# A change to a kernel

A Trainium2 kernel in Tile. Each change is traced through the code before it is run; then its result is given, and at the end why.

## The inputs

From the reference program:

~~~python
D_MODEL = 1024
BATCH = 1
SEQ = 512
DEPTH = 2
CTX_LEN = 256
GRID_W = 64
HEAD_DIM = 64
N_HEADS_A = 8
N_KV_A = 2
N_HEADS_B = 8
N_KV_B = 2
WINDOW = 128
BLOCK = 128
D_FF = -(-8 * D_MODEL // (3 * 256)) * 256
ROPE_THETA = 10000.0
NORM_EPS = 1e-6
NEG_INF = -1e30
Q_A = N_HEADS_A * HEAD_DIM
KV_A = N_KV_A * HEAD_DIM
Q_B = N_HEADS_B * HEAD_DIM
KV_B = N_KV_B * HEAD_DIM
IN_SIZES = (Q_A, KV_A, KV_A, Q_B, KV_B, KV_B, D_MODEL, D_MODEL)
IN_COLS = Q_A + 2 * KV_A + Q_B + 2 * KV_B + 2 * D_MODEL
ROPE_BASE = 10000.0
RW_HEADS = 4
RW_HEAD_DIM = 64
RW_DIM = RW_HEADS * RW_HEAD_DIM
RW_DECAY_RANK = 32
RW_A_RANK = 32
RW_V_RANK = 32
RW_GATE_RANK = 64
RW_GN_EPS = 64e-5
RW_IN = 3 * RW_DIM + RW_DECAY_RANK + RW_A_RANK + RW_GATE_RANK
RET_HEADS = 4
RET_HEAD_DIM = 64
RET_DIM = RET_HEADS * RET_HEAD_DIM
RET_CHUNK = 128
RET_IN = 4 * RET_DIM
MLA_HEADS = 8
MLA_NOPE = 64
MLA_ROPE = 32
MLA_V = 64
MLA_Q_RANK = 384
MLA_KV_RANK = 256
MLA_DIM = MLA_HEADS * MLA_V
ATTN_BLOCK = 128
def setup_inputs(seed=0):
    out = dict(first_inputs(seed))
    for name, value in second_inputs(seed + 1).items():
        if name != "x":
            out[name + "_2"] = value
    return out
def setup_inputs(seed=0):
    import zlib
    import numpy as np
    out = dict(_drawn_inputs(seed))
    spreads = {}
    factors = {'b_ada': 2.802,
     'norm1_g': 8.0,
     'norm2_g': 4.044,
     'q_norm_g': 8.0,
     'k_norm_g': 8.0,
     'sink_a': 8.0,
     'rw_w2_2': 3.706,
     'rw_a0_2': 3.879,
     'rw_k_k_2': 3.875,
     'rw_gn_w_2': 2.873,
     'rw_gn_b_2': 8.0,
     'rw_v0_2': 200.0,
     'mla_q_norm_2': 7.486,
     'mla_kv_norm_2': 4.463,
     'rw_v1_2': 8.0,
     'rw_v2_2': 8.0}
    for name, (base, spread) in spreads.items():
        noise = np.random.default_rng([zlib.crc32(name.encode()), seed]).standard_normal(out[name].shape)
        drawn = base * np.exp(spread * noise) if base else spread * noise
        out[name] = jnp.asarray(drawn.astype(out[name].dtype))
    for name, factor in factors.items():
        out[name] = (out[name] * factor).astype(out[name].dtype)
    return out
~~~

## The kernel

This version passes the check below. Parts that the changes do not touch are left out, as marked.

~~~python
import itertools
import math
from contextlib import ExitStack
import numpy as np
import concourse.bass as bass
import concourse.tile as tile
from concourse import mybir
F32 = mybir.dt.float32
F32R = mybir.dt.float32r
BF16 = mybir.dt.bfloat16
I32 = mybir.dt.int32
AF = mybir.ActivationFunctionType
ALU = mybir.AluOpType
AX = mybir.AxisListType
PSUM = bass.MemoryType.PSUM
DRAM = bass.MemoryType.DRAM
T = 512
# ... lines 18 to 23 left out
TM_BUFS, QS_BUFS, RAW_BUFS, W_BUFS = 5, 3, 2, 3
# ... lines 25 to 27 left out
BASE = 8
# ... lines 29 to 39 left out
class Kern:
    def __init__(self, tc, d, out, ctx, V):
# ... lines 42 to 46 left out
        self.const = E(tc.tile_pool(name="const", bufs=1))
# ... lines 48 to 83 left out
    def bank(self, tag="b"):
        pool, n = self.banks[tag]
        return self.t(pool, [128, 1024 if tag.isupper() else 512], F32, tag, n)
    def t(self, pool, shape, dt=F32, tag="t", bufs=None):
        self.uid += 1
        return pool.tile(shape, dt, tag=tag, name=f"{tag}_{self.uid}", bufs=bufs)
    def one(self, pool, shape, dt=F32, name="o"):
# ... lines 91 to 97 left out
    def feat(self, pool, kt, keys, dt=F32, name="f"):
        return {k: [self.one(pool, [128, SEGN[k]], dt, name) for _ in range(kt)] for k in keys}
    def load_w(self, ap, pool=None):
        nc = self.nc
        kt = ap.shape[1]
# ... lines 103 to 115 left out
    def mm(self, out, l, r, start, stop):
        self.nc.tensor.matmul(out, l, r, start=start, stop=stop)
# ... lines 118 to 120 left out
        for _ in self.proj_steps(chunks, H, seg, ps):
# ... lines 122 to 169 left out
        for _ in range(3):
# ... lines 171 to 194 left out
    def silu_c(self, sp):
        nc, d, c = self.nc, self.d, self.const
        self.mod = [c.tile([128, 6, KD, 2], F32, name=f"mod{l}") for l in range(2)]
        row = self.one(sp, [4, 512], F32, "crow")
# ... lines 199 to 206 left out
        for i in range(4):
            ps, part = self.bank("p"), slice(512 * i, 512 * i + 512)
# ... lines 209 to 214 left out
    def start(self, sp, X, H):
# ... lines 216 to 218 left out
        def scaled(s, tag):
            nb = s.n // 128
            st, bc = self.bank(tag)[:, :nb], self.bank(tag)[:, :s.n]
# ... lines 222 to 248 left out
        A = self.one(self.const, [128, 2, KD], F32, "A")
# ... lines 250 to 252 left out
        W, ps = {}, {}
# ... lines 254 to 273 left out
        cs = []
        sums = [self.bank("g"), self.bank("g")]
# ... lines 276 to 296 left out
        for k in range(KD):
# ... lines 298 to 305 left out
            nc.vector.scalar_tensor_tensor(A[:, :, k], m[:, 1, k], b1[:, k:k + 1], self.vec[:, g0 + k:g0 + k + 1].to_broadcast([128, 2]),
                                           op0=ALU.add, op1=ALU.mult)
            split(LAT, k)
            for j, o in enumerate(W):
# ... lines 310 to 313 left out
        def context(values):
            norm = scaled(CTX, "g")
            for _ in range(3):
# ... lines 317 to 323 left out
    def ada_tile(self, l, w, k, raw, junk):
# ... lines 325 to 331 left out
        if k == KD - 1:
            b0 = self.V[f"b_ada{l}"] + w * KD
            nv = 1 if l == 1 and w >= 2 else 2
            nc.vector.tensor_tensor(m[:, w, :, :nv], m[:, w, :, :nv],
                                    self.vec[:, b0:b0 + KD].unsqueeze(2).to_broadcast([128, KD, nv]), op=ALU.add)
    def ada_some(self, n):
        nc, d = self.nc, self.d
        for _ in range(min(n, len(self.ada_todo))):
# ... lines 340 to 344 left out
    def mod_cols(self, l, which):
        nc, m = self.nc, self.mod[l]
        g0 = self.V["norm1" if which == 0 else "norm2"] + l * KD
        A = []
        for v in range(1 if l == 1 and which else 2):
            a = self.one(self.const, [128, KD], F32, "A")
            nc.vector.scalar_tensor_tensor(a, m[:, 3 * which + 1, :, v], 1.0, self.vec[:, g0:g0 + KD], op0=ALU.add, op1=ALU.mult)
            A.append(a)
        return A, m[:, 3 * which]
# ... lines 354 to 359 left out
    def rope(self, ps, tab, out, g=None):
# ... lines 361 to 371 left out
    def head_sums(self, st, sq):
        for b in range(sq.shape[1] // 128):
            self.mm(st[:, b, 0:2], sq[:, 128 * b:128 * b + 128], self.bones, True, True)
# ... lines 375 to 382 left out
    def normalised(self, pool, y, sums, nb, rd, out, q):
        nc = self.nc
        ps = self.bank("t")[:2 * nb, :128]
# ... lines 386 to 388 left out
        nc.scalar.copy(rc, ps)
# ... lines 390 to 392 left out
        for z in range(2):
            q.dma_start(out=bc[64 * z:64 * z + 64], in_=rd[z:z + 1].to_broadcast([64, nb, 128]))
# ... lines 395 to 398 left out
    def transposed(self, P, blocks, hi, lo, dst):
        nc = self.nc
        i = 0
        while i < len(blocks):
            left = len(blocks) - i
            most = (left + 1) // 2 if left > 4 else left
            grp = blocks[i:i + 1]
            while len(grp) < most and blocks[i + len(grp)][1] == grp[-1][1] + 1:
                grp.append(blocks[i + len(grp)])
            n = len(grp)
            ps = self.bank("t")
            for m, (c, _) in enumerate(grp):
                self.turn(ps[:, 128 * m:128 * m + 128], P[:, c:c + 128])
            src = ps[:, :128 * n].rearrange("p (a b) -> p a b", b=128)
            h, o = dst(hi, grp[0][1], n), dst(lo, grp[0][1], n)
            nc.scalar.copy(h, src)
            nc.vector.tensor_tensor(o, src, h.bitcast(F32), op=ALU.subtract)
            i += n
    def pv_out(self, ps, y, r0, n):
        nc, y = self.nc, y[r0:r0 + 64]
        nc.scalar.copy(y, ps[64:128, :n])
        nc.vector.tensor_tensor(y, ps[0:64, :n], y, op=ALU.add)
    def attention(self, l, br, pool, qd, kst, V, keep, rq, segs, B):
# ... lines 422 to 427 left out
        lag = PLAG[l]["AB".index(br)]
        steps = [[] for _ in range(sum(lag) + 1)]
        for h in range(8):
# ... lines 431 to 440 left out
            for pair in range(2):
                uses = {kb: [] for kb in range(6)}
                for ii in range(2):
                    i = 2 * pair + ii
                    S = self.bank("S")
                    Q = qs[:, 128 * i:128 * i + 128]
                    if br == "A":
# ... lines 448 to 454 left out
                    if br == "A" and i > 0:
                        masks.append((c0, self.mge))
                    if br == "A" and i < 3:
# ... lines 458 to 460 left out
                    for m, (cc, mk) in enumerate(masks):
# ... lines 462 to 467 left out
                    if br == "A":
# ... lines 469 to 471 left out
                    blocks = [(c0 + 128 * (kb - kb0), kb) for kb in range(kb0, kb1 + 1)] + [(512, 4), (640, 5)]
                    for _, kb in blocks:
                        uses[kb].append(ii)
                    def turned(P=P, blocks=blocks, ii=ii, pair=pair, out=out):
                        if ii == 0:
                            out[pair] = [self.t(pool, [128, 6, 256], F32R, "pt", B["pt"]) for _ in range(2)]
                        self.transposed(P, blocks, *out[pair], lambda t, kb, cnt: t[:, kb:kb + cnt, 128 * ii:128 * ii + 128])
                    steps[lag[0]].append(turned)
                    self.advance(steps)
                def values(pair=pair, uses=uses, h=h, a=a, kv=kv, yt=yt, out=out):
# ... lines 482 to 485 left out
                    for n_, kb in enumerate(order):
# ... lines 487 to 493 left out
            if CTX in segs:
                S = self.bank("S")
                for ii in range(2):
# ... lines 497 to 499 left out
                    if br == "A":
# ... lines 501 to 506 left out
                    if br == "A":
# ... lines 508 to 510 left out
                    def turned(P=P, ii=ii, out=out):
                        if ii == 0:
                            out[2] = [self.t(pool, [128, 6, 256], F32R, "pt", B["pt"]) for _ in range(2)]
# ... lines 514 to 531 left out
        for _ in self.fin:
# ... lines 533 to 539 left out
    def qk_tile(self, l, br, j, st, pool, H, segs, tabs, ptags, w=None, first=None, between=None):
        nc, V = self.nc, self.V
        w = w or self.ahead and self.ahead.pop(0) or self.load_w(self.d[f"wqk{l}"][(0 if br == "A" else 5) + j])
        t = self.t(pool, [128, 768], F32, "k", 2)
        g = None if br == "A" else V["k_norm" if j == 4 else "q_norm"] + 2 * l
        for s in segs:
# ... lines 546 to 553 left out
            if not ptags:
                cp = self.tm(s.n)
                nc.scalar.copy(cp, ps)
                ps = cp
            if br == "B":
                sq = self.t(pool, [128, 512], F32, "sq", 2)[:, :s.n]
                nc.scalar.activation(sq, ps, AF.Square)
                self.pend.append((sq, st[:, (o + s.off) // 128:(o + s.off + s.n) // 128]))
# ... lines 562 to 575 left out
            elif br == "A":
                nc.scalar.copy(dst, ps)
# ... lines 578 to 580 left out
    def mean_squares(self):
        sq, st = self.pend.pop(0)
        pst = self.bank("l")[:, :sq.shape[1] // 64].rearrange("p (b c) -> p b c", c=2)
        self.head_sums(pst, sq)
        self.nc.vector.tensor_scalar(st, pst, 1.0 / 64, EPS, op0=ALU.mult, op1=ALU.add)
    def k_proj(self, l, br, pool, sp, H, segs, tabs, ptags, B, w=None, first=None, between=None):
        nc = self.nc
        st = self.sml(12).rearrange("p (b c) -> p b c", c=2) if br == "B" else None
        k = yield from self.qk_tile(l, br, 4, st, sp, H, segs, tabs, ptags, w, first, between)
        if br == "B":
            while self.pend:
                self.mean_squares()
            r = self.rsqrt(st.rearrange("p b c -> p (b c)"), 12)
            for o, n in ((0, T), (T, C)):
                bc = self.bank("l")[:, :n]
                for b in range(n // 128):
                    for hh in range(2):
                        c = 2 * (o // 128 + b) + hh
                        self.mm(bc[64 * hh:64 * hh + 64, 128 * b:128 * b + 128], r[:, c:c + 1].to_broadcast([128, 64]),
# ... lines 600 to 605 left out
        for j in range(2):
            st = self.t(pool, [128, 2, 768], F32R, "kst", B["kst"])
            for z, src in enumerate((hi, lo)):
                for y in range(2):
                    nc.sync.dma_start(out=st[64 * y:64 * y + 64, z].bitcast(F32), in_=src[64 * j:64 * j + 64].bitcast(F32))
            out.append(st)
        return out
    def q_proj(self, l, br, pool, sp, H, segs, tabs, qd, ptags, norm=None, ws=None, first=None):
# ... lines 614 to 616 left out
        if br == "B":
            st = self.one(pool, [128, nb, 8], F32, "stB")
        for j in range(4):
            q = yield from self.qk_tile(l, br, j, st[:, :, 2 * j:2 * j + 2] if br == "B" else None, sp, H, segs, tabs, ptags,
# ... lines 621 to 624 left out
            if br == "A":
# ... lines 626 to 628 left out
            else:
                nc.scalar.copy(hi, q)
# ... lines 631 to 635 left out
            if l == 0 and br == "A":
                self.ada_some(1)
        if br == "A":
# ... lines 639 to 641 left out
        r = self.rsqrt(st.rearrange("p b c -> p (b c)"), nb * 8)
# ... lines 643 to 645 left out
    def tok_proj(self, ps, ws, H, s, b):
        i = 0
        for c in range(2):
            hi = ws[c][0].rearrange("p (a b) n -> p a (b n)", b=2)
            lo = ws[c][1].rearrange("p (a b) n -> p a (b n)", b=2)
            for kk in range(4):
                kt = 4 * c + kk
                xh, xl = (X[s][kt][:, 128 * b:128 * b + 128] for X in H)
# ... lines 654 to 657 left out
    def v_proj(self, l, pool, H, tag="t"):
# ... lines 659 to 661 left out
        for tb in range(6):
# ... lines 663 to 667 left out
            src = ps.rearrange("p (h d) -> p h d", d=64)
            nc.scalar.copy(v[:, :, 0:64], src)
            nc.vector.tensor_tensor(v[:, :, 64:128], src, v[:, :, 0:64].bitcast(F32), op=ALU.subtract)
            Vt.append(v)
        return Vt
    def gates(self, l, sp, H, segs, keep):
        nc = self.nc
        tot = keep.shape[3]
        for n in range(KD):
            for g in range(2):
                w = self.load_w(self.d[f"wg{l}"][n, g])
                st = self.t(sp, [128, 768], F32, "qs", QS_BUFS) if l == 0 else self.t(sp, [128, tot], F32, "gst", 3)
                big = None if self.filling else self.bank("S")
                for s in segs:
# ... lines 682 to 684 left out
                    nc.scalar.activation(st[:, o:o + s.n], ps, AF.Tanh, scale=0.5)
                nc.sync.dma_start(out=keep[n, g], in_=st)
# ... lines 687 to 719 left out
    def residual(self, wd, nkt, a, x, gcol, plan, done, norm=None, pre=None):
        nc = self.nc
        es = ExitStack()
        for ns, segs in plan:
# ... lines 724 to 731 left out
            for i, s in enumerate(segs):
                late = sum(n < KD - W_BUFS for n in ns) if i and len(ns) > 1 else 0
                for j, n in enumerate(ns[late:] + ns[:late]):
# ... lines 735 to 756 left out
    def ffn(self, wgu, wd, H, x, gcol, segs, start, last, parts, done, ada=0, scales=None, norm=None, after=None, pre=None, angles=False):
# ... lines 758 to 760 left out
        for pi, nf in enumerate(parts):
            with ExitStack() as es:
# ... lines 763 to 766 left out
                if pi == 0:
                    todo = start + todo[1 + max((f for f, _ in start), default=-1):]
                for i, (f, sg) in enumerate(todo):
# ... lines 770 to 811 left out
    def block1(self):
# ... lines 813 to 815 left out
        for l in range(2):
# ... lines 817 to 819 left out
            B = dict(kst=3 + l, pt=4, P=3, qst=2, yt=2)
            es_a, es_ps, es_p = (ExitStack() for _ in range(3))
# ... lines 822 to 828 left out
            tabs = [self.one(sp, [128, T], F32, "rope") for _ in range(2)]
# ... lines 830 to 834 left out
            if l == 0:
                self.psum(es_s, p=5, g=3)
                pre = self.pool(es_s, "pre", "right")
                with ExitStack() as es:
                    qs = [self.t(sp, [128, 768], F32, "qs", QS_BUFS) for _ in range(3)]
# ... lines 840 to 845 left out
                kA = self.run(self.k_proj(0, "A", kq, sp, H, segs, tabs, True, B, W[4], first[4], context(gen)))
                self.run(self.q_proj(0, "A", None, sp, H, segs, tabs, qd[0], True, None, W, first))
# ... lines 848 to 850 left out
            if l == 1:
                norm = self.mod_norm(X, accs, CTX, A, sh, H, "l", "t")
                self.run(self.q_proj(l, "A", None, sp, H, segs, tabs, qd[0], True, norm))
                kA = self.run(self.k_proj(l, "A", kp, sp, H, [LAT, CTX], tabs, True, B))
# ... lines 855 to 871 left out
            self.attention(l, "A", ap, qd[0], kA, VA, y[0], None, segs, B)
# ... lines 873 to 886 left out
            if l == 0:
# ... lines 888 to 891 left out
                X["ctx"] = [self.one(xcp, [128, C], F32, "xc") for _ in range(KD)]
# ... lines 893 to 897 left out
                for h in H:
                    h["ctx"] = [self.one(hp, [128, C], F32R, "hc") for _ in range(KD)]
# ... lines 900 to 914 left out
            A, sh = self.mod_cols(l, 1)
            self.residual(lambda n, k0, kn: d[f"wo{l}"][n][:, k0:k0 + kn], KD, H, X, self.gate_cols(l, 0),
                          self.plan(segs, [s0, s1], 5), done, self.mod_norm(X, accs, s0, A, sh, H, "b", "b"),
                          lambda: self.ahead.extend(self.load_w(d[f"wgu{l}"][0, i]) for i in range(2)))
            norm = self.mod_norm(X, accs, s1, A, sh, H, "b", "b")
            start = [(0, [s0]), (1, [s0, s1]), (0, [s1])]
            gt = lambda: self.gate_cols(l, 1)
            if l == 0:
                def after():
                    nonlocal A, sh
                    A, sh = self.mod_cols(1, 0)
                    return self.mod_norm(X, accs, LAT, A, sh, H, "b", "b")
# ... lines 927 to 960 left out
    def spread(self, r, tag, out):
        ps = self.bank(tag)
        self.spread_into(r, ps)
        self.nc.scalar.copy(out, ps)
    def spread_into(self, r, ps):
        for b in range(r.shape[1]):
            self.mm(ps[:, 128 * b:128 * b + 128], r[:, b:b + 1].to_broadcast([128, 128]), self.ident, True, True)
    def token_sums(self, accs, tag):
        st = self.bank(tag)
        for i, acc in enumerate(accs):
            for b in range(4):
                self.mm(st[:, 4 * i + b:4 * i + b + 1], acc[:, 128 * b:128 * b + 128], self.ones, True, True)
        return st
# ... lines 974 to 978 left out
    def angle_tables(self, pool, wk):
# ... lines 980 to 982 left out
        nc.sync.dma_start(out=pi_, in_=d["positions"].to_broadcast([128, T]))
# ... lines 984 to 1014 left out
        sn, cs = parts[1], rem
        nc.scalar.activation(cs, r, AF.Abs)
        nc.scalar.activation(sn, r, AF.Sin)
        h = self.vec[:, V + 1:V + 2]
        nc.scalar.activation(cs, cs, AF.Sin, bias=h, scale=-1.0)
        res = []
        for rows, n in ((0, 64), (64, 32)):
            tabs = []
            for src in (cs, sn):
                t = self.one(pool, [128, T], F32, "tab")
                for o in range(0, 128, n):
                    nc.sync.dma_start(out=t[o:o + n], in_=src[rows:rows + n])
# ... lines 1027 to 1029 left out
    def head_rstd(self, sqs, scale, eps, tag, floor=None):
        nc = self.nc
        n = len(sqs)
        pst = self.bank(tag)[:, :8 * n].rearrange("p (j b c) -> p j b c", b=4, c=2)
        for j, sq in enumerate(sqs):
            self.head_sums(pst[:, j], sq)
        v = self.sml(8 * n)
        flat = pst.rearrange("p j b c -> p (j b c)")
# ... lines 1038 to 1043 left out
        for j in range(n):
            ps = self.bank(tag)
            for b in range(4):
                for h in range(2):
                    c = 8 * j + 2 * b + h
                    self.mm(ps[64 * h:64 * h + 64, 128 * b:128 * b + 128], r[:, c:c + 1].to_broadcast([128, 64]), self.ident, True, True)
# ... lines 1050 to 1053 left out
        ps = self.bank(tag or next(self.lb))
# ... lines 1055 to 1071 left out
    def rwkv(self, l, pool, r, k, v, mis, mix, vf, C2):
        nc, V, vec = self.nc, self.V, self.vec
        col = lambda nm, j: vec[:, V[nm] + 2 * l + j:V[nm] + 2 * l + j + 1]
        S = lambda: self.t(pool, [128, T + 1], F32, "s", 8)[:, :T]
        rw2 = C2["rw2"][l]
# ... lines 1077 to 1096 left out
        else:
            ps = self.bank("r")
            for j in range(2):
                self.mm(ps[0:32], C2["v1"][:, j], v[j], j == 0, j == 1)
            lr = S()
            nc.scalar.copy(lr[0:32], ps[0:32])
            hv = self.one(pool, [128, 2], F32, "hv")
            nc.vector.tensor_scalar(hv, vec[:, V["rw_v0"]:V["rw_v0"] + 2], 0.5, None, op0=ALU.mult)
            for j in range(2):
# ... lines 1106 to 1108 left out
                self.mm(ps, C2["v2"][:, 128 * j:128 * j + 128], lr[0:32], True, True)
# ... lines 1110 to 1114 left out
        return [lambda j=j: self.rwkv_pair(l, j, pool, S, col, half, rw2, r[j], k[j], v[j], kkn[j], mis, mix[j], C2) for j in range(2)]
    def rwkv_pair(self, l, j, pool, S, col, half, rw2, r, k, v, kkn, mis, mix, C2):
        nc = self.nc
        v4 = lambda t: t.rearrange("p (u t) -> p u t", t=128)
        v8 = lambda t: t.rearrange("p (c t) -> p c t", t=64)
        js = slice(128 * j, 128 * j + 128)
        hs = [slice(0, 64), slice(64, 128)]
        us = [slice(128 * u, 128 * u + 128) for u in range(4)]
        hu = [(h, u) for u in range(4) for h in range(2)]
        R = lambda: self.bank("r")
        ps = R()
        self.mm(ps, rw2[0:32, js], mis[0:32], True, True)
        lw = S()
        nc.scalar.activation(lw, ps, AF.Tanh, bias=half[:, j:j + 1], scale=0.5)
        nc.vector.tensor_scalar(lw, lw, 1.0, -0.5 * math.exp(-0.5), op0=ALU.add, op1=ALU.mult)
        ps = R()
        self.mm(ps, rw2[32:64, js], mis[32:64], True, True)
        a = S()
        nc.scalar.activation(a, ps, AF.Tanh, bias=half[:, 2 + j:3 + j], scale=0.5)
        nc.vector.tensor_scalar(a, a, 0.5, 0.5, op0=ALU.mult, op1=ALU.add)
        L = S()
        nc.vector.tensor_tensor_scan(L, C2["reset"], lw, 0.0, op0=ALU.mult, op1=ALU.add)
        D = S()
        nc.vector.tensor_tensor(v8(D), v8(L), v8(L)[:, :, 31:32].to_broadcast([128, 8, 64]), op=ALU.subtract)
        Es = self.t(pool, [128, 8], F32, "Es", 2)
        nc.vector.tensor_tensor(Es[:, 0:7], v8(D)[:, 0:7, 63], v8(L)[:, 1:8, 31], op=ALU.add)
        nc.scalar.activation(Es[:, 0:7], Es[:, 0:7], AF.Exp)
        nc.vector.tensor_tensor(lw, D, lw, op=ALU.subtract)
        nc.scalar.activation(lw, lw, AF.Exp)
        nc.scalar.activation(L, D, AF.Exp)
        nc.scalar.activation(D, D, AF.Exp, scale=-1.0)
        e0, e1, em = lw, L, D
        km = S()
        nc.vector.tensor_scalar(km, a, -1.0, col("rw_k_a", j), op0=ALU.add, op1=ALU.mult)
        nc.vector.scalar_tensor_tensor(km, km, 1.0, k, op0=ALU.add, op1=ALU.mult)
        ZR = self.t(pool, [128, 4, 2, 128], F32, "zr", 1)
        nc.vector.scalar_tensor_tensor(ZR[:, :, 0], v4(kkn), -1.0, v4(e0), op0=ALU.mult, op1=ALU.mult)
        nc.gpsimd.tensor_tensor(ZR[:, :, 1], v4(r), v4(e1), op=ALU.mult)
        bt, kt = S(), S()
# ... lines 1154 to 1169 stand in the diff
            for u in range(4):
                self.turn(ps[:, us[u]], src[:, us[u]])
            t = self.t(pool, [128, T], F32, "tok", 3)
            nc.scalar.copy(t, ps)
            tok.append(v4(t))
        VT, BtT, KtT = tok
        BB = [v4(self.t(pool, [128, T], F32, "BB", 2)) for _ in range(2)]
        ps = R()
        for u in range(4):
            self.turn(ps[:, us[u]], ZR[:, u, 0])
        for h in range(2):
# ... lines 1181 to 1187 stand in the diff
        ps = R()
# ... lines 1189 to 1203 stand in the diff
            row, pr = C8("row", 8), C8("pr", 2)
            n = BASE - 1 - m
            nc.vector.stream_shuffle(row[:, :, m + 1:], nb[:, :, m + 1:], [p // BASE * BASE + m for p in range(32)])
# ... lines 1207 to 1214 stand in the diff
            part = lambda t, z: t.rearrange("p e (n z b) -> p e n z b", z=2, b=b)[:, :, :, z]
            pv = lambda p: p.rearrange("p (e n b) -> p e n b", e=4, b=b)
            for h in range(2):
# ... lines 1218 to 1232 stand in the diff
        WU = []
# ... lines 1234 to 1240 stand in the diff
        M, G = S(), S()
        par_of = lambda t, par, nu: t.rearrange("p (u z t) -> p u z t", z=2, t=64)[:, 0:nu, par]
        psg, psm = [R(), R()], [None, None]
        for u in range(4):
            o = slice(64 * u, 64 * u + 64)
            for h in range(2):
                for par in range(2 if u < 3 else 1):
                    rs = hs[par]
                    self.mm(psg[par][hs[h], o], BtT[rs, u, hs[h]], WU[h][rs, u, 64:128], True, False)
                    self.mm(psg[par][hs[h], o], KtT[rs, u, hs[h]], VT[rs, u, hs[h]], False, True)
        es = Es.rearrange("p (u z) -> p u z", z=2)
        for par in range(2):
            nu = 4 - par
            src = v8(psg[par])[:, 0:nu]
            nc.vector.tensor_tensor(par_of(G, par, nu), src, es[:, 0:nu, par].unsqueeze(2).to_broadcast([128, nu, 64]), op=ALU.mult)
        psm = [R(), R()]
        for u in range(4):
            o = slice(64 * u, 64 * u + 64)
            for h in range(2):
                for par in range(2 if u < 3 else 1):
                    rs = hs[par]
                    self.mm(psm[par][hs[h], o], WU[h][rs, u, 0:64], BtT[rs, u, hs[h]], True, True)
        for par in range(2):
            nu = 4 - par
            src = v8(psm[par])[:, 0:nu]
            nc.vector.tensor_tensor(par_of(M, par, nu), src, C2["i2"].unsqueeze(1).to_broadcast([128, nu, 64]), op=ALU.add)
        st = [None, v8(G)[:, 0]]
        Sa = S()
        for c in range(1, 7):
            ps = R()[:, 0:64]
            for h in range(2):
                self.mm(ps[hs[h]], v8(M)[hs[h], c], st[c][hs[h]], True, True)
# ... lines 1273 to 1293 stand in the diff
        sq = S()
        nc.scalar.activation(sq, y, AF.Square)
        bc = self.head_rstd([sq], 1.0 / 64, 64e-5, "r")[0]
        nc.vector.scalar_tensor_tensor(y, y, col("rw_gn_w", j), bc, op0=ALU.mult, op1=ALU.mult)
        nc.vector.scalar_tensor_tensor(y, y, col("rw_gn_b", j), bon, op0=ALU.add, op1=ALU.add)
        ps = R()
        self.mm(ps, rw2[64:128, js], mis[64:128], True, True)
        nc.vector.tensor_tensor(y, y, ps, op=ALU.mult)
        nc.sync.dma_start(out=mix, in_=y)
    def ret_inputs(self, l, pools, H, bc, r, tab):
        nc = self.nc
        qk = [None] * 4
        for i, j in enumerate((0, 2, 1, 3)):
# ... lines 1307 to 1329 left out
    def mla_inputs(self, l, pool, H, bc, tab, dst, acc, bl):
# ... lines 1331 to 1339 left out
        def latents(nm, j0, n):
            g0 = self.V[f"mla_{nm}_norm"] + n * l
            hi, lo = [], []
            for j in range(n):
# ... lines 1344 to 1347 left out
                a, b = (self.t(pool, [128, T], F32R, "lat", 8) for _ in range(2))
# ... lines 1349 to 1399 left out
    def retention(self, l, pool, src, mix):
        nc = self.nc
        qk, vs, gs = src
        tags = itertools.cycle("llm")
        for p in range(2):
# ... lines 1405 to 1408 left out
            for j in range(4):
                n = T - 128 * j
                ts = []
                for h in range(2):
                    hs = slice(64 * h, 64 * h + 64)
                    ps = self.bank(next(tags))[:, :n]
                    self.mm(ps, k[hs, 128 * j:128 * j + 128], q[hs, 128 * j:], True, True)
# ... lines 1416 to 1420 left out
            y, sq = (self.t(pool, [128, T], F32, "ry", 2) for _ in range(2))
            nc.scalar.copy(y, pso)
# ... lines 1423 to 1427 left out
    def mla(self, l, pool, slots, src, mix):
# ... lines 1429 to 1433 left out
        steps = [[] for _ in range(sum(MLAG) + 1)]
        for h in range(8):
            if h % 2 == 0:
                vf = self.t(pool, [128, 4, 2, 64], F32, "vf", 1)
                nc.sync.dma_start(out=vf, in_=src["v"][:, :, 64 * h:64 * h + 128].rearrange("b p (h d) -> p b h d", d=64))
                Vt = self.t(pool, [128, 4, 2, 128], F32R, "mv", 2)
                nc.scalar.copy(Vt[:, :, :, 0:64], vf)
# ... lines 1441 to 1444 left out
            for nm in "qk":
                f = next(ring["f"])[0:96]
                if nm == "q":
                    nc.sync.dma_start(out=f, in_=src["q"][h])
                else:
                    nc.sync.dma_start(out=f[0:64], in_=src["k"][h])
                    nc.sync.dma_start(out=f[64:96], in_=src["kr"])
                a, b = (self.t(pool, [128, T], F32R, "qk96", 8)[0:96] for _ in range(2))
                nc.scalar.copy(a, f)
# ... lines 1454 to 1457 left out
            for pair in range(2):
                for ii in range(2):
# ... lines 1460 to 1462 left out
                    qs = slice(128 * i, 128 * i + 128)
# ... lines 1464 to 1470 left out
                    def turned(P=P, i=i, ii=ii, pair=pair, out=out):
                        if ii == 0:
                            out[pair] = [self.t(pool, [128, 4, 256], F32R, "mpt", 4) for _ in range(2)]
# ... lines 1474 to 1497 left out
        for _ in self.fin:
            pass
    def block2(self):
        nc, d = self.nc, self.d
        X, H, accs, es_H = self.X, self.H2, self.acc2, self.es_H
        vec, V = self.vec, self.V
        gcols = lambda nm, l: vec[:, V[nm] + KD * l:V[nm] + KD * l + KD]
        es2 = ExitStack()
        cp = self.pool(es2, "c2")
        C2 = {}
        C2["rw2"] = [self.one(cp, [128, 256], F32, "rw2") for _ in range(2)]
        for l in range(2):
            nc.sync.dma_start(out=C2["rw2"][l], in_=d["rw2"][l])
        C2["v1"] = self.one(cp, [128, 2, 32], F32, "v1")
        nc.sync.dma_start(out=C2["v1"], in_=d["rwv1"])
        C2["v2"] = self.one(cp, [32, 256], F32, "v2")
# ... lines 1514 to 1526 stand in the diff
        vf = self.dram.tile([2, 128, T], F32, name="vfirst")
        tab_r, tab_m = self.tabs2
        for l in range(2):
            DT = lambda nm, shape: self.dram.tile(shape, F32, name=f"{nm}{l}")
            mixd = DT("mix", [KD, 128, T])
            sm = dict(q=DT("mlaq", [8, 96, T]), k=DT("mlak", [8, 64, T]), kr=DT("mlakr", [32, T]), v=DT("mlav", [4, 128, T]))
            with ExitStack() as es:
                es_l = ExitStack()
                self.psum(es, r=4)
                self.psum(es_l, "right", l=2, b=2)
                rp = self.pool(es, "rw")
                bc, slots = X["lat"][7], X["lat"][:7]
                ahead = [self.w2proj(l, 6, H)]
                st = self.token_sums(accs, "r")
                rs = self.inv_sqrt(st[:, 0:4], 1.0 / 1024)
                if l == 0:
                    s2 = self.sml(4)
                    nc.vector.tensor_tensor(s2, st[:, 4:8], rs, op=ALU.mult)
                    nc.vector.tensor_tensor(s2, s2, rs, op=ALU.mult)
                    r2 = self.inv_sqrt(s2, 1.0 / 1024)
                    r1, rs = rs, self.one(self.const, [128, 4], F32, "rst")
                    nc.vector.tensor_tensor(rs, r1, r2, op=ALU.mult)
                ahead += [self.w2proj(l, j, H) for j in (2, 3)]
                self.spread(rs, "r", bc)
                r, k, v, mis = self.rw_inputs(l, rp, H, bc, slots, ahead)
                self.stream = "R"
                for pair in self.rwkv(l, rp, r, k, v, mis, mixd, vf, C2):
                    pair()
                self.stream = "L"
                es_r, es_mix, es_ps = (ExitStack() for _ in range(3))
                rps = [self.pool(es_r, "ret0", "right")]
                self.lo = "vector"
                inputs = self.ret_inputs(l, rps, H, bc, rs, tab_r)
# ... lines 1560 to 1566 left out
            with ExitStack() as es:
                self.stream = "A"
# ... lines 1569 to 1575 left out
            self.stream = "A"
# ... lines 1577 to 1619 left out
            else:
# ... lines 1621 to 1629 left out
                def final(s):
                    st, nb = self.bank(), s.n // 128
                    for b in range(nb):
                        o = slice(128 * b, 128 * b + 128)
                        self.mm(st[:, b:b + 1], s.acc({"lat": self.acc})[:, o], self.ones, True, False)
                        self.mm(st[:, b:b + 1], last[s][:, o], self.ones, False, True)
                    v, r = self.sml(nb), self.sml(nb)
                    nc.vector.tensor_scalar(v, st[:, :nb], 1.0 / 1024, EPS, op0=ALU.mult, op1=ALU.add)
# ... lines 1638 to 1649 left out
                for _ in final(HALVES[1]):
# ... lines 1651 to 1665 left out
def constants():
    rows = T // 64
    row = np.repeat(np.arange(rows, dtype=np.float32), 64)
    col = np.tile(np.arange(64, dtype=np.float32), rows)
    inv = (np.float32(10000.0) ** (-np.arange(0, 32, 2, dtype=np.float32) / np.float32(32))).astype(np.float32)
# ... lines 1671 to 1673 left out
    for p in range(128):
        dd = p % 64
        ax, half, j = dd // 32, (dd % 32) // 16, dd % 16
        rope[p, 0] = cos[:, ax, j]
        rope[p, 1] = sin[:, ax, j] * (1 if half else -1)
    cf = np.zeros((128, 139), np.float32)
    cf[:, 0:128] = np.eye(128)
    cf[:, 128] = 1
    cf[0:64, 129] = 1
    cf[64:128, 130] = 1
    cf[:, 131:139] = -0.5
    i, j = np.arange(128)[:, None], np.arange(128)[None, :]
    cm = np.zeros((128, 256), np.float32)
# ... lines 1687 to 1696 stand in the diff
    dec = np.where(df[:, None, :] >= 0, np.exp(lg[None, :, None] * np.maximum(df, 0)[:, None, :]), 0.0) / 8.0
    inv32 = (10000.0 ** (-np.arange(0, 64, 2, dtype=np.float32) / 64.0)).astype(np.float32)
    inv16 = (10000.0 ** (-np.arange(0, 32, 2, dtype=np.float32) / 32.0)).astype(np.float32)
    inv = np.zeros((128, 2), np.float32)
    inv[0:64, 0] = np.concatenate([-inv32[:16], inv32[:16], -inv32[16:], inv32[16:]])
    inv[64:96, 0] = np.concatenate([-inv16, inv16])
    inv[:, 1] = math.pi / 2
    return dict(rope=rope, cf=cf, cm=cm, m2=m2, dec=np.ascontiguousarray(dec.astype(np.float32)), inv=inv)
def cols(a, kt):
    return np.asarray(a).reshape(kt, 128).T
def wtiles(w):
    K, N = w.shape
    return np.ascontiguousarray(w.reshape(K // 128, 128, N // 128, 128).transpose(2, 1, 0, 3))
# ... lines 1710 to 1712 left out
def pack(I):
# ... lines 1714 to 1722 left out
    half = np.concatenate([np.arange(16, 32), np.arange(0, 16), np.arange(48, 64), np.arange(32, 48)])
    add("b_ada0", cols(I["b_ada"][0], 48))
    add("b_ada1", cols(I["b_ada"][1], 48))
    for nm in ("norm1", "norm2"):
        add(nm, np.concatenate([cols(I[nm + "_g"][l], KD) for l in range(2)], axis=1))
    for nm in ("q_norm", "k_norm"):
        g = I[nm + "_g"]
        add(nm, np.stack([np.tile(v, 2) for l in range(2) for v in (g[l], g[l][half])], axis=1))
# ... lines 1731 to 1737 left out
    for l in range(2):
        wi = I["w_in"][l]
        out[f"wqk{l}"] = np.concatenate([wtiles(wi[:, 0:640]), wtiles(wi[:, 768:1408])])
        wv = np.concatenate([wi[:, 640:768], wi[:, 1408:1536]], axis=1)
# ... lines 1742 to 1745 left out
        out[f"wp{l}"] = np.concatenate([wtiles(I["w_proj_a"][l]), wtiles(I["w_proj_b"][l])], axis=2)
# ... lines 1747 to 1751 left out
    for nm in ("attn_norm", "ffn_norm"):
        add(nm, np.concatenate([cols(J[nm][l], KD) for l in range(2)], axis=1))
    add("final2", cols(J["final_norm"], KD))
    add("rw_mu", np.concatenate([cols(J["rw_mu"][l], 7) for l in range(2)], axis=1))
    for nm in ("rw_w0", "rw_a0", "rw_k_k", "rw_k_a", "rw_r_k", "rw_gn_w", "rw_gn_b"):
        add(nm, np.concatenate([cols(J[nm][l].reshape(-1), 2) for l in range(2)], axis=1))
    add("rw_v0", cols(J["rw_v0"][0], 2))
    add("mla_q_norm", np.concatenate([cols(J["mla_q_norm"][l], 3) for l in range(2)], axis=1))
    add("mla_kv_norm", np.concatenate([cols(J["mla_kv_norm"][l], 2) for l in range(2)], axis=1))
    out["positions"] = np.ascontiguousarray(J["positions"])
    out["rw2"] = np.ascontiguousarray(np.concatenate([J["rw_w2"], J["rw_a2"], J["rw_g2"]], axis=1))
    out["rwv1"] = np.ascontiguousarray(J["rw_v1"][0].reshape(2, 128, 32).transpose(1, 0, 2))
    out["rwv2"] = np.ascontiguousarray(J["rw_v2"][0])
    order = np.concatenate([np.arange(0, 16), np.arange(32, 48), np.arange(16, 32), np.arange(48, 64)])
    order = np.concatenate([64 * h + order for h in range(4)])
    for l in range(2):
# ... lines 1768 to 1770 left out
        out[f"w2in{l}"] = np.concatenate([
            wtiles(wi[:, :896]), wtiles(ret[:, 0:256][:, order]), wtiles(ret[:, 256:512][:, order]), wtiles(ret[:, 768:1024]),
            wtiles(wi[:, 1920:2560]), wtiles(np.concatenate([kr] * 4, axis=1))])
# ... lines 1774 to 1783 left out
        out[f"w2out{l}"] = wtiles(np.concatenate([wo[:256], wo[512:]]))
# ... lines 1785 to 1789 left out
    out["vec"] = np.ascontiguousarray(np.concatenate(vec, axis=1))
# ... lines 1791 to 1806 left out
~~~

## The check

Each version is built for the chip and then run in the instruction-level simulator with its race detector on. The run must end, and the outputs must be finite and agree with the reference within bounds. A version can fail by a data race, a semaphore race, a deadlock, NaN or inf, wrong values, a read of memory that it has not written, or a refusal by the build. The simulator fills memory that was never written with NaN and refuses most reads of bytes that still belong to an earlier tile. Tile gives a tile its slot at its first write; tiles of one tag take their slots in the order in which the code first writes them, while other ready work may be reordered; a deadlock over slots is found when the kernel is built.

## Change 1, to the kernel above

~~~diff
--- before.py
+++ after.py
@@ -1154,16 +1154,20 @@
         nc.gpsimd.tensor_tensor(a, a, kkn, op=ALU.mult)
         nc.vector.tensor_tensor(bt, a, em, op=ALU.mult)
         nc.vector.tensor_tensor(kt, km, em, op=ALU.mult)
-        AB = {}
-        for u in range(4):
+        AB = [self.t(pool, [128, 4, 4, 64], F32, "A", 2) for _ in range(2)]
+        for w in range(2):
             ps = [R(), R()]
-            for src, o in ((bt, 0), (kt, 256)):
-                for h in range(2):
-                    self.mm(ps[h][:, o:o + 256], src[hs[h], us[u]], ZR[hs[h], u].rearrange("p z t -> p (z t)"), True, True)
+            for u in (0, 1):
+                for z, src in enumerate((bt, kt)):
+                    o = 256 * u + 128 * z
+                    for par in range(2):
+                        for h in range(2):
+                            c = slice(128 * (2 * w + u) + 64 * par, 128 * (2 * w + u) + 64 * par + 64)
+                            self.mm(ps[h][hs[par], o:o + 128], src[hs[h], c], ZR[hs[h], 2 * w + u, :, hs[par]], True, True)
             for h in range(2):
-                AB[h, u] = self.t(pool, [128, T], F32, "A", 8)
-                z2 = lambda t: t.rearrange("p (z t) -> p z t", z=2)
-                nc.vector.tensor_tensor(z2(AB[h, u]), z2(ps[h]), C2["m4"].unsqueeze(1).to_broadcast([128, 2, 256]), op=ALU.mult)
+                g4 = lambda t: t.rearrange("p (g t) -> p g t", t=128)
+                nc.vector.tensor_tensor(AB[h][:, 2 * w:2 * w + 2].rearrange("p u (z y) t -> p (u z) (y t)", z=2), g4(ps[h]),
+                                        C2["m4"].unsqueeze(1).to_broadcast([128, 4, 128]), op=ALU.mult)
         tok = []
         for src in (v, bt, kt):
             ps = R()
@@ -1181,7 +1185,8 @@
             nc.scalar.copy(BB[h][:, :, 0:64], v4(ps)[:, :, hs[h]])
         ps = R()
         for h, u in hu:
-            self.mm(v4(ps)[:, u, hs[h]], AB[h, u][:, 256:384], VT[:, u, hs[h]], True, True)
+            for rs in hs:
+                self.mm(v4(ps)[rs, u, hs[h]], AB[h][rs, u, 2], VT[rs, u, hs[h]], True, True)
         for h in range(2):
             nc.scalar.copy(BB[h][:, :, 64:128], v4(ps)[:, :, hs[h]])
         nc.vector.scalar_tensor_tensor(km, r, col("rw_r_k", j), km, op0=ALU.mult, op1=ALU.mult)
@@ -1189,15 +1194,15 @@
         self.mm(ps, C2["bd"], km, True, True)
         bon = self.t(pool, [128, T], F32, "bon", 1)
         nc.vector.tensor_tensor(bon, ps, v, op=ALU.mult)
-        X4 = lambda tag, n: self.t(pool, [128, 4, 128], F32, tag, n)
+        X4 = lambda tag, n: self.t(pool, [128, 4, 64], F32, tag, n)
         C8 = lambda tag, n: self.t(pool, [128, 8, BASE], F32, tag, n)
         xs, xts = [X4("x", 4) for _ in range(2)], [X4("x", 4) for _ in range(2)]
         blocks = lambda t: t.rearrange("p u (n i) -> p u n i", i=BASE)
         nb, xb = C8("nb", 1), C8("xb", 1)
+        same = C2["same"].unsqueeze(1).to_broadcast([128, 4, 64])
         for h in range(2):
             xt = xts[h]
-            for u in range(4):
-                nc.gpsimd.tensor_tensor(xt[:, u], AB[h, u][:, 0:128], C2["same"], op=ALU.mult)
+            nc.gpsimd.tensor_tensor(xt, AB[h][:, :, 0], same, op=ALU.mult)
             nc.vector.tensor_reduce(nb[:, 4 * h:4 * h + 4], xt.rearrange("p u (n i) -> p u i n", i=BASE), axis=AX.X, op=ALU.add)
         nc.gpsimd.tensor_copy(xb, C2["eye"].unsqueeze(1).to_broadcast([128, 8, BASE]))
         for m in range(BASE - 1):
@@ -1207,8 +1212,8 @@
             nc.vector.tensor_tensor(pr[:, :, m + 1:], row[:, :, m + 1:], xb[:, :, m:m + 1].to_broadcast([128, 8, n]), op=ALU.mult)
             nc.vector.tensor_tensor(xb[:, :, m + 1:], xb[:, :, m + 1:], pr[:, :, m + 1:], op=ALU.add)
         for h in range(2):
-            nc.vector.tensor_tensor(blocks(xts[h]), xb[:, 4 * h:4 * h + 4].unsqueeze(2).to_broadcast([128, 4, 128 // BASE, BASE]),
-                                    blocks(C2["same"].unsqueeze(1).to_broadcast([128, 4, 128])), op=ALU.mult)
+            nc.vector.tensor_tensor(blocks(xts[h]), xb[:, 4 * h:4 * h + 4].unsqueeze(2).to_broadcast([128, 4, 64 // BASE, BASE]),
+                                    blocks(same), op=ALU.mult)
             nc.vector.transpose(out=xs[h], in_=xts[h])
         for lev in range(BASE.bit_length() - 1, 6):
             b = 1 << lev
@@ -1218,15 +1223,17 @@
                 xt, x = xts[h], xs[h]
                 tt = X4("tt", 2)
                 nc.gpsimd.memset(tt, 0.0)
-                ps = R()[:, :256]
+                ps = R()[:, :128]
                 for u in range(4):
-                    self.mm(ps[:, 64 * u:64 * u + 64], AB[h, u][:, 0:128], part(x, 0)[:, u], True, True)
+                    for rs in hs:
+                        self.mm(ps[rs, 32 * u:32 * u + 32], AB[h][rs, u, 0], part(x, 0)[rs, u], True, True)
                 nc.vector.tensor_tensor(part(tt, 0), pv(ps),
-                                        C2["lev"][:, lev - BASE.bit_length() + 1].rearrange("p (n b) -> p n b", b=b).unsqueeze(1).to_broadcast([128, 4, 64 // b, b]),
+                                        C2["lev"][:, lev - BASE.bit_length() + 1].rearrange("p (n b) -> p n b", b=b).unsqueeze(1).to_broadcast([128, 4, 32 // b, b]),
                                         op=ALU.mult)
-                ps = R()[:, :256]
+                ps = R()[:, :128]
                 for u in range(4):
-                    self.mm(ps[:, 64 * u:64 * u + 64], tt[:, u], part(xt, 1)[:, u], True, True)
+                    for rs in hs:
+                        self.mm(ps[rs, 32 * u:32 * u + 32], tt[rs, u], part(xt, 1)[rs, u], True, True)
                 nc.vector.tensor_tensor(part(xt, 1), part(xt, 1), pv(ps), op=ALU.add)
                 if lev < 5:
                     nc.vector.transpose(out=x, in_=xt)
@@ -1234,7 +1241,8 @@
         for h in range(2):
             ps = R()
             for u in range(4):
-                self.mm(ps[:, us[u]], xts[h][:, u], BB[h][:, u], True, True)
+                for rs in hs:
+                    self.mm(ps[rs, us[u]], xts[h][rs, u], BB[h][rs, u], True, True)
             t = S()
             nc.scalar.copy(t, ps)
             WU.append(v4(t))
@@ -1273,21 +1281,25 @@
             nc.vector.scalar_tensor_tensor(v8(Sa)[:, c], ps, Es[:, c:c + 1], v8(G)[:, c], op0=ALU.mult, op1=ALU.add)
             st.append(v8(Sa)[:, c])
         ps = R()
-        for h, u in hu:
-            self.mm(ps[hs[h], us[u]], WU[h][:, u, 0:64], AB[h, u][:, 128:256], True, True)
+        for c in range(8):
+            rs, u, cs = hs[c % 2], c // 2, slice(64 * c, 64 * c + 64)
+            for h in range(2):
+                self.mm(ps[hs[h], cs], WU[h][rs, u, 0:64], AB[h][rs, u, 1], True, True)
         RP = S()
         nc.vector.tensor_tensor(v4(RP), v4(ps), ZR[:, :, 1], op=ALU.add)
-        psy = R()
-        for u in range(4):
+        psy = [R(), R()]
+        for c in range(8):
+            rs, u, cs = hs[c % 2], c // 2, slice(64 * c, 64 * c + 64)
             for h in range(2):
-                self.mm(psy[hs[h], us[u]], WU[h][:, u, 64:128], AB[h, u][:, 128:256], True, False)
-                self.mm(psy[hs[h], us[u]], VT[:, u, hs[h]], AB[h, u][:, 384:512], False, False)
-                for c in (2 * u, 2 * u + 1):
-                    if c:
-                        cs = slice(64 * c, 64 * c + 64)
-                        self.mm(psy[hs[h], cs], st[c][hs[h]], RP[hs[h], cs], False, c % 2 == 1)
+                self.mm(psy[h][hs[h], cs], WU[h][rs, u, 64:128], AB[h][rs, u, 1], True, False)
+            for h in range(2):
+                self.mm(psy[h][hs[h], cs], VT[rs, u, hs[h]], AB[h][rs, u, 3], False, c == 0)
+            for h in range(2):
+                if c:
+                    self.mm(psy[h][hs[h], cs], st[c][hs[h]], RP[hs[h], cs], False, True)
         y = S()
-        nc.scalar.copy(y, psy)
+        nc.scalar.copy(y[hs[0]], psy[0][hs[0]])
+        nc.vector.tensor_copy(y[hs[1]], psy[1][hs[1]])
         ps = R()
         self.mm(ps, C2["bdm"], y, True, True)
         nc.vector.tensor_tensor(y, y, ps, op=ALU.subtract)
@@ -1514,13 +1526,13 @@
         nc.sync.dma_start(out=C2["v2"], in_=d["rwv2"])
         m = self.one(cp, [128, d["m2"].shape[1]], F32, "m2")
         nc.sync.dma_start(out=m, in_=d["m2"])
-        C2["m4"] = m[:, 0:256]
-        C2["same"] = m[:, 256:384]
-        C2["i2"] = m[:, 384:448]
-        C2["bd"] = m[:, 448:576]
-        C2["bdm"] = m[:, 576:704]
-        C2["eye"] = m[:, 704:704 + BASE]
-        C2["lev"] = m[:, 704 + BASE:].rearrange("p (a b) -> p a b", b=64)
+        C2["m4"] = m[:, 0:128]
+        C2["same"] = m[:, 128:192]
+        C2["i2"] = m[:, 192:256]
+        C2["bd"] = m[:, 256:384]
+        C2["bdm"] = m[:, 384:512]
+        C2["eye"] = m[:, 512:512 + BASE]
+        C2["lev"] = m[:, 512 + BASE:].rearrange("p (a b) -> p a b", b=32)
         C2["reset"] = self.one(cp, [128, T], F32, "reset")
         nc.gpsimd.memset(C2["reset"], 1.0)
         nc.gpsimd.memset(C2["reset"].rearrange("p (c t) -> p c t", t=64)[:, :, 0], 0.0)
@@ -1687,10 +1699,9 @@
     cm[:, 0:128] = np.where(j >= i, 0, -1e30)
     cm[:, 128:256] = np.where(j <= i, 0, -1e30)
     same = (i // 64) == (j // 64)
-    strict, incl = same & (i < j), same & (i <= j)
-    e = np.arange(64)[None, :]
-    levels = [i // b == 2 * (e // b) + 1 for b in (2, 4, 8, 16, 32) if b >= BASE]
-    m2 = np.concatenate([strict, incl, i // BASE == j // BASE, np.concatenate([np.eye(64)] * 2), same, same / 64.0,
+    own, e = i % 64, np.arange(64)[None, :]
+    levels = [own // b == 2 * (e[:, :32] // b) + 1 for b in (2, 4, 8, 16, 32) if b >= BASE]
+    m2 = np.concatenate([own < e, own <= e, own // BASE == e // BASE, np.concatenate([np.eye(64)] * 2), same, same / 64.0,
                          i % BASE == np.arange(BASE)[None, :], *levels], axis=1).astype(np.float32)
     lg = np.log(1.0 - 2.0 ** (-5.0 - np.arange(4)))
     df = np.arange(T)[None, :] - np.arange(128)[:, None]
~~~

### Trace

1. The diff, hunk by hunk.
- Hunk 1154: `AB` becomes two tiles [128,4,4,64], tag "A", 2 bufs; matmuls write 64-partition, 128-column pieces of two "r" banks; `m4` is 128 wide.
- Hunk 1181: the `AB·VT` matmul splits over `rs in hs`, one "r" bank.
- Hunk 1189: `X4` shrinks to [128,4,64]; one GpSimd multiply by broadcast `same`.
- Hunk 1207: block broadcast 64//BASE.
- Hunk 1218: level matmuls split over `rs`, `ps` 128 columns, `lev` 32 wide.
- Hunk 1234: `WU` matmul splits over `rs`, one bank.
- Hunk 1273: the `RP` matmul loops over chunks `c` in one bank; `psy` becomes two banks; `y` is copied by ScalarE and VectorE.
- Hunks 1514 and 1687: new offsets and contents of `m2`.

2. Constants. Widths: 64+64, 64, 64, 128, 128, 8, then three levels of 32. Offsets are 0:128, 128:192, 192:256, 256:384, 384:512, 512:520, 520:616, matching the `C2` slices; `lev` is [128,3,32]. For b=8, partition 8 has `own // 8 == 1`, met by e in 0..7; partition 56 gives 7, met by e in 24..31. These are the old masks per 64-chunk. The declaration of `d["m2"]` is left out.

3. `AB` values and coverage. For w=0,u=0,z=0: o=0; last trip w=1,u=1,z=1: o=384, c=448:512 for par=1. Both `par` cover all partitions, so each bank is fully written. The right operand `ZR[hs[h], 2w+u, :, hs[par]]` is [64,2,64], dim 0 a partition slice and later dims inside the row, 128 output columns. Group g=2u+z of the bank maps to `(u z)` with `(y t)`, so index 0 is bt·Z, 1 bt·R, 2 kt·Z, 3 kt·R, masked strict, inclusive, strict, inclusive. The old column ranges 0:128, 128:256, 256:384, 384:512 map onto indices 0..3, as every new read uses them.

4. `AB` banks. Do two row tiles share a bank? The row tile follows where the operands start in SBUF: `src[hs[h], c]` and `ZR[hs[h]…]` start at 64h, and the output is `ps[h]`. Each bank receives one row tile only; `par` changes the column tile. Every matmul has start and stop set and nothing accumulates. Closed by `ps[h][hs[par], …]`.

5. Slots. Tag "A": both tiles are written at w=0 and live until the `psy` loop, 2 of 2 slots; the second pair's writes follow the release. Tag "r" has 4 banks; at `psy` two are held, the earlier `ps` having been read into `RP`; the following `ps = R()` needs one more. SBUF use falls from 8×2 KiB to 2×4 KiB. No cycle appears.

6. Hunks 1181, 1218, 1234. Here one bank takes both row tiles: `mm(v4(ps)[rs, u, hs[h]], AB[h][rs, u, 2], VT[rs, u, hs[h]])`. With rs=hs[0] the tile is (0,0) and writes quadrants 0-1; with rs=hs[1] it is (64,64) and writes quadrants 2-3. The Trainium skill, "PSUM — Partial Sum Buffer", quotes the vendor that different row tiles may not access one bank at once, while its measured error is for one bank × quadrant, and engines on different quadrants of a bank ran clean. These pairs never share a quadrant, so the measured condition is not met. The stricter bank-wide reading remains an open doubt for all three places.

7. The `RP` matmul. The line is `self.mm(ps[hs[h], cs], WU[h][rs, u, 0:64], AB[h][rs, u, 1], True, True)` with `rs = hs[c % 2]` and a single `ps = R()`. By hand:
- c=0,h=0: operands on partitions 0:64, output partitions 0:64, columns 0:64.
- c=0,h=1: operands 0:64, output 64:128, columns 0:64.
- c=1,h=0: operands 64:128, output 0:64, columns 64:128.
- c=1,h=1: operands 64:128, output 64:128, columns 64:128.
- c=4 returns to operands 0:64; c=7,h=1 ends on operands 64:128, output 64:128, columns 448:512.

So quadrants 0-1 of one bank are written by row tile 0 (c=0,h=0) and, two instructions later, by row tile 64 (c=1,h=0), each 64 fp32 columns wide in the same 64×64 tiling. The PSUM page states that two TensorE writes from different row tiles of one tiling mode into one bank × quadrant raise the collision error at four or more columns.

8. Is anything ordering them? The Trainium skill, "TensorE: Matmul & The Clock Gate", states that matmuls start and end in program order but that those on distinct row groups run concurrently, starting a few nanoseconds apart. Program order therefore does not separate the writes. All operands (`WU`, `AB`) are complete before the loop, so no data wait lies between them; the columns are disjoint, so no write-after-write exists either. Tile gives two TensorE instructions on one bank queue order only. The removed form contracted over all 128 partitions, a single row tile. The neighbouring `psg[par]` and `psm[par]`, which also have operands on `rs` and outputs on `hs[h]`, spend one bank per `par`; the new loop does not. The conflict arises at c=0→1 and at each of the seven chunk changes, on every schedule.

9. The `psy` loop. Bank `psy[h]` takes outputs on `hs[h]`. For c=2,h=1: the first two matmuls use rows 0:64, the third `st[c][hs[h]]`, `RP[hs[h], cs]` uses rows 64:128, accumulating onto the same columns with one matmul to the other bank in between. For c=0→1 the row tile of bank 0 changes from 0 to 64 likewise. Splitting by `h` does not separate row tiles, so this is a second site of the same kind, met later. The written-bits are sound: each group in a bank finishes (stop at `c == 0` or at the third matmul) before the next start.

10. Values of the inversion. `xt` row p holds the chunk-local column; the reduce over n picks its own 8-block. The 32×32 block transpose of [128,4,64] treats rows 32:64, columns 32:64 as a diagonal block; it is last used after lev=4 (b=16, span 32), where off-diagonal blocks are zero. At lev=5, `part` gives [128,4,1,32], 128 columns in `ps`, `32 // b` = 1. `tt` is memset before its partial write. Shapes agree: lhsT [64,64], right operand 32 columns.

11. The `y` copies. ScalarE reads `psy[0][0:64]`, VectorE `psy[1][64:128]`: separate banks, both halves written over all 512 columns, and `y` fully covered before the `bdm` matmul. GpSimd touches only SBUF.

12. Weighing. Shapes, constants, slots and values hold, and no unwritten read appears. Step 7 is a bank × quadrant shared by two row tiles with no ordering, certain in the first pair of layer 0; step 9 follows; step 6 would come earlier under the bank-wide reading and is the same class of fault. The forecast is a PSUM bank conflict reported as a data race, with some chance that queue order is accepted or that the build refuses it instead.

Verdict before the run: it fails with a data race (chance of passing: 27 in 100).

### Result

The version failed with a data race.

~~~text
PsumBankConflict: PSUM bank conflict (core 0): PE WRITE(r_3436_18741) and the earlier PE WRITE(r_3436_18741) both use PSUM bank 3, partitions 0-31, and nothing orders them: the earlier instruction is PE instruction #11315 and engine PE is only synchronized with PE instructions through #11309. PSUM collision: two Tensor Engine matmuls from different row tiles (stationary operands at SBUF partitions 0 and 64, tiling mode 64x64) write the same PSUM bank quadrant (partitions 0-63 and 0-63) without ordering. The PE array runs different row tiles of one tiling mode concurrently; on trn2 this is NRT error 1004 (PSUM_COLLISION) at 4 or more fp32 columns per matmul and silently wrong sums at 1-2 columns.
Prior Instruction I-18742 :  PE Matmult out=[dt.float32@r_3436_18741_set:[[512, 64], [1, 64]]] in=[dt.float32@A_3363_18360_set+64:[[1024, 64], [1, 64]], dt.float32@s_3420_18651_set:[[513, 64], [1, 64]]] start_tensor_calc=True stop_tensor_calc=True tile_size=(64, 64) tile_position=(0, 0) 
Current Instruction I-18744 :  PE Matmult out=[dt.float32@r_3436_18741_set+64:[[512, 64], [1, 64]]] in=[dt.float32@A_3363_18360_set+65600:[[1024, 64], [1, 64]], dt.float32@s_3420_18651_set+32832:[[513, 64], [1, 64]]] start_tensor_calc=True stop_tensor_calc=True tile_size=(64, 64) tile_position=(64, 0) 
~~~

## Trying a fix

Step 7 found it: I-18742 is c=0, h=0 (`tile_position=(0, 0)`), and I-18744 is c=1, h=0, `A` offset 65600 = 64·1024 + 64, output +64. Step 9's loop has the same slip. Each bank needs one row tile, including the state products.

~~~diff
--- before.py
+++ after.py
@@ -1281,24 +1281,29 @@
             nc.vector.scalar_tensor_tensor(v8(Sa)[:, c], ps, Es[:, c:c + 1], v8(G)[:, c], op0=ALU.mult, op1=ALU.add)
             st.append(v8(Sa)[:, c])
-        ps = R()
+        psr = [R(), R()]
         for c in range(8):
             rs, u, cs = hs[c % 2], c // 2, slice(64 * c, 64 * c + 64)
             for h in range(2):
-                self.mm(ps[hs[h], cs], WU[h][rs, u, 0:64], AB[h][rs, u, 1], True, True)
+                self.mm(psr[c % 2][hs[h], cs], WU[h][rs, u, 0:64], AB[h][rs, u, 1], True, True)
         RP = S()
-        nc.vector.tensor_tensor(v4(RP), v4(ps), ZR[:, :, 1], op=ALU.add)
+        for par in range(2):
+            nc.vector.tensor_tensor(par_of(RP, par, 4), par_of(psr[par], par, 4), ZR[:, :, 1, hs[par]], op=ALU.add)
         psy = [R(), R()]
         for c in range(8):
             rs, u, cs = hs[c % 2], c // 2, slice(64 * c, 64 * c + 64)
             for h in range(2):
-                self.mm(psy[h][hs[h], cs], WU[h][rs, u, 64:128], AB[h][rs, u, 1], True, False)
+                self.mm(psy[c % 2][hs[h], cs], WU[h][rs, u, 64:128], AB[h][rs, u, 1], True, False)
             for h in range(2):
-                self.mm(psy[h][hs[h], cs], VT[rs, u, hs[h]], AB[h][rs, u, 3], False, c == 0)
+                self.mm(psy[c % 2][hs[h], cs], VT[rs, u, hs[h]], AB[h][rs, u, 3], False, c == 0 or c % 2 != h)
             for h in range(2):
                 if c:
-                    self.mm(psy[h][hs[h], cs], st[c][hs[h]], RP[hs[h], cs], False, True)
+                    self.mm(psy[h][hs[h], cs], st[c][hs[h]], RP[hs[h], cs], c % 2 != h, True)
         y = S()
-        nc.scalar.copy(y[hs[0]], psy[0][hs[0]])
-        nc.vector.tensor_copy(y[hs[1]], psy[1][hs[1]])
+        for par in range(2):
+            nc.scalar.copy(par_of(y, par, 4), par_of(psy[par], par, 4))
+        for par in range(2):
+            h = 1 - par
+            yo = par_of(y, par, 4)[hs[h], h:]
+            nc.vector.tensor_tensor(yo, yo, par_of(psy[h], par, 4)[hs[h], h:], op=ALU.add)
         ps = R()
         self.mm(ps, C2["bdm"], y, True, True)
~~~

Banks `psr[k]` and `psy[k]` now take only operands starting at partition 64k. Where chunk parity differs from `h`, the state product is its own group and VectorE adds it; chunk 0 has none, and `h:` skips it. Every column read is written. Tag "r" peaks at its four banks: `psr` and `psy` together, with `psr` freed once `RP` exists. The risks are a slip in slicing the views or a fault hidden later; both look small. Chance of passing: 87 in 100.

The patched version passed the check.

The run confirms that separating the row tiles removes the reported conflict; the `psy` half was not tested alone, and nothing ran on a chip. The patch cures the fault. It gives up accumulating half the state products in place, and `psr` and `psy` together fill tag "r", as `psg` and `psm` already do. "Each bank needs one row tile" is too strong: `v4(ps)[rs, u, hs[h]]` still uses both, on separate quadrants. Under the bank-wide reading, step 6's three places would need mending, and so would the unchanged `self.mm(ps[hs[h]], v8(M)[hs[h], c], st[c][hs[h]], True, True)`, which also puts both row tiles in one bank on separate quadrants.

## Why change 1 failed

The deciding rule comes from the message and from the Trainium skill, "PSUM — Partial Sum Buffer": different row tiles of one tiling mode run concurrently, and two of them writing one bank × quadrant without ordering collide, as here with disjoint columns. At 64 columns a chip would end with error 1004.

Before the change, the `RP` product contracted over all 128 partitions, so one row tile wrote its bank.

The trace in hindsight. Steps 7 and 8 decided it, and they hold. The result settles two doubts of step 12: queue order is not accepted, and the build did not refuse. The doubt of step 6 is settled for the checker only: its three earlier sites raised nothing and stay in the patched version; the bank-wide reading stays open on a chip. The loop of step 9 never ran far enough to be reported, and the patched version no longer mixes row tiles there. Step 2 rested on the left-out declaration of `d["m2"]`. "First pair of layer 0" in step 12 is likely, but the message names no layer.

To carry over. When a 128-row matmul is split into 64-row pieces, tabulate for each PSUM bank the operand start partition against the output partitions of neighbouring matmuls. Two row tiles of one tiling mode must not write the same quadrant of one bank without a wait or an explicit drain between them, even with disjoint columns.
